# A change to a kernel

A Trainium2 kernel in raw Bass. Each change is traced through the code before it is run; then its result is given, and at the end why.

## The inputs

From the reference program:

~~~python
D_MODEL = 1024
BATCH = 1
SEQ = 256
DEPTH = 2
GRID_W = 64
CTX_LEN = 256
HEAD_DIM = 64
A_HEADS = 8
A_KV_HEADS = 2
ROPE_THETA = 10000.0
Q_BLOCK = 128
B_HEADS = 4
WIN_ROWS_MAX = 8
WIN_COLS = 16
C_CH = 256
C_SHORT = 3
C_POS_BANDS = 16
C_POS_DIM = 2 * C_POS_BANDS + 1
C_FILTER_HIDDEN = 64
C_DECAY_TARGET = 1e-2
C_FAST_DECAY = 0.3
C_SLOW_DECAY = 1.5
A_W = A_HEADS * HEAD_DIM
A_KV_W = A_KV_HEADS * HEAD_DIM
B_W = B_HEADS * HEAD_DIM
MIX_W = A_W + B_W + C_CH
A_Q0 = 0
A_K0 = A_Q0 + A_W
A_V0 = A_K0 + A_KV_W
B_Q0 = A_V0 + A_KV_W
B_K0 = B_Q0 + B_W
B_V0 = B_K0 + B_W
C0 = B_V0 + B_W
PROJ_W = C0 + 3 * C_CH
N_EXPERTS = 64
TOP_K = 8
N_GROUPS = 8
TOPK_GROUPS = 4
EXPERT_HIDDEN = 128
SHARED_HIDDEN = 256
ROUTED_SCALE = 2.5
DN_ALPHA = (2 * DEPTH) ** 0.25
DN_BETA = (8 * DEPTH) ** -0.25
LN_EPS = 1e-6
RMS_EPS = 1e-6
kernel_name = "hybrid_dit_gqa_natten_hyena_moe"
F32 = jnp.float32
~~~

The reference program's inputs, by name, type and shape:

~~~text
x: float32 [1, 256, 1024]
c: float32 [1, 1024]
ctx: float32 [1, 256, 1024]
c_ctx: float32 [1024]
ada_w: float32 [2, 1024, 6144]
ada_b: float32 [2, 6144]
w_in: float32 [2, 1024, 2304]
q_gain: float32 [2, 64]
k_gain: float32 [2, 64]
nat_rpb: float32 [2, 4, 15, 31]
hy_conv_w: float32 [2, 3, 768]
hy_conv_b: float32 [2, 768]
hy_f_w1: float32 [2, 33, 64]
hy_f_b1: float32 [2, 64]
hy_f_w2: float32 [2, 64, 64]
hy_f_b2: float32 [2, 64]
hy_f_w3: float32 [2, 64, 512]
hy_freq: float32 [2, 2, 64]
hy_skip: float32 [2, 256]
w_out: float32 [2, 1024, 1024]
ln1_g: float32 [2, 1024]
ln1_b: float32 [2, 1024]
router_w: float32 [2, 1024, 64]
router_b: float32 [2, 64]
exp_w1: float32 [2, 64, 1024, 128]
exp_w3: float32 [2, 64, 1024, 128]
exp_w2: float32 [2, 64, 128, 1024]
sh_w1: float32 [2, 1024, 256]
sh_w3: float32 [2, 1024, 256]
sh_w2: float32 [2, 256, 1024]
ln2_g: float32 [2, 1024]
ln2_b: float32 [2, 1024]
~~~

## The kernel

This version passes the check below. Parts that the changes do not touch are left out, as marked.

~~~python
import math
from contextlib import ExitStack
import concourse.bass as bass
import numpy as np
from concourse import mybir
F32 = mybir.dt.float32
BF16 = mybir.dt.bfloat16
F32R = mybir.dt.float32r
I32 = mybir.dt.int32
U32 = mybir.dt.uint32
ALU = mybir.AluOpType
ACT = mybir.ActivationFunctionType
AX = mybir.AxisListType
P = 128
DEPTH = 2
D = 1024
KD = D // P
SEQ = 256
# ... lines 19 to 32 left out
POS = 2 * BANDS + 1
FHID = 64
HALF = 512
TILES = 4
STREAMS = ((0, 1), (2, 3))
# ... lines 38 to 121 left out
for _n, _w in (("ident", P), ("cos", 2 * 32), ("sin", 2 * 32), ("iota", SEQ), ("iota_expert", 1), ("key_row", DEPTH * EXPERTS), ("key", DEPTH),
               ("starts", DEPTH * (EXPERTS + 1)),
               ("before8", 64), ("high", TILES), ("low", TOP_K), ("plus", 3), ("pick", 8)):
    CONST[_n] = (_at, _at + _w)
    _at += _w
CONST_W = _at
# ... lines 128 to 133 left out
def constants():
# ... lines 135 to 139 left out
    tab = np.zeros((P, CONST_W), np.float32)
    def put(a, table, name, v):
        a[:, table[name][0]:table[name][1]] = v
    put(tab, CONST, "ident", np.eye(P))
    put(tab, CONST, "cos", np.cos(ang).reshape(2, P, 32).transpose(1, 0, 2).reshape(P, 64))
    put(tab, CONST, "sin", np.sin(ang).reshape(2, P, 32).transpose(1, 0, 2).reshape(P, 64))
    put(tab, CONST, "iota", np.arange(SEQ))
# ... lines 147 to 149 left out
    put(tab, CONST, "key_row", keys.reshape(1, DEPTH * EXPERTS))
    tab[0:EXPERTS, CONST["key"][0]:CONST["key"][1]] = keys.T
    put(tab, CONST, "starts", np.concatenate([strip_starts(l) for l in range(DEPTH)]))
    put(tab, CONST, "iota_expert", np.arange(P)[:, None])
    g = np.arange(GROUPS)
    put(tab, CONST, "before8", (g[None, :] < g[:, None]).reshape(1, 64))
    put(tab, CONST, "high", np.arange(TILES)[None, :] * P * TOP_K + np.arange(P)[:, None] // 16 * 16 * TOP_K)
    put(tab, CONST, "low", np.arange(P)[:, None] % 16 * TOP_K + np.arange(TOP_K)[None, :] + 1)
    for h in (0, 1):
        for w in (0, 1):
            for v in (0, 1):
                tab[32 * (2 * w + h) + v, CONST["pick"][0] + 4 * h + 2 * w + v] = 1.0
    tab[2 * 32:4 * 32, CONST["plus"][0]] = 1.0
    tab[0:2 * 32, CONST["plus"][0] + 2] = 1.0
# ... lines 164 to 188 left out
    return {"tab": tab, "once": once, "dft": dft, "mask": np.ascontiguousarray(mask),
            "pos": np.ascontiguousarray(z), "decay": np.ascontiguousarray(both)}
# ... lines 191 to 226 left out
def plan():
# ... lines 228 to 240 left out
    for l in range(DEPTH):
# ... lines 242 to 255 left out
        for t in range(TILES)[2 if l else 0:]:
# ... lines 257 to 259 left out
        for t in range(TILES):
# ... lines 261 to 272 left out
        for i in range(n + PV_LAG):
# ... lines 274 to 276 left out
            if l == 0 and i in ADA_JOBS:
                jobs.add(("ada", ADA_JOBS.index(i)), "vector")
# ... lines 279 to 305 left out
        jobs.add(("pos", l), "vector")
# ... lines 307 to 319 left out
def last_job(it):
    kind, l = it[0], it[1]
    return {"mixc": ("yh", l, 1), "wo": ("wo", l, TILES - 1, 1),
            "win": (("q", l, TILES - 1), ("kv", l, TILES - 1), ("bqk", l, 3), ("c", l, 3), ("c", l, 5))[it[-1] if kind == "win" else 0]}[kind]
# ... lines 324 to 328 left out
def hybrid_backbone(nc, a, out, scratch):
# ... lines 330 to 334 left out
    with ExitStack() as ctx:
        def sb(name, cols, dt=F32, rows=P):
            return ctx.enter_context(nc.sbuf_tensor(name, [rows, cols], dt))
        def sem(name):
            return ctx.enter_context(nc.semaphore(name))
        X = sb("residual", TILES * D)[:, :].rearrange("p (t d) -> p t d", t=TILES)
        HN = sb("tokens_h", TILES * D)[:, :].rearrange("p (t d) -> p t d", t=TILES)
        HT = sb("features_h", KD * HALF)[:, :].rearrange("p (k t) -> p k t", k=KD)
        QKV = sb("qkv", TILES * D)[:, :].rearrange("p (t d) -> p t d", t=TILES)
        BQK_ = sb("b_qk", 4 * HALF)
# ... lines 345 to 355 left out
        TAB = sb("tab", CONST_W)
        GAIN = sb("gains", DEPTH * 2 * HEAD)[:, :].rearrange("p (l w d) -> p l w d", l=DEPTH, w=2)
        HYC = sb("hyena_columns", DEPTH * 26)[:, :].rearrange("p (l c) -> p l c", l=DEPTH)
# ... lines 359 to 365 left out
        SIL = sb("silu_a", HIDDEN)
        ACTV = sb("expert_act", HIDDEN)
        ACTT = sb("expert_act_T", P)
        CS = sb("cond", KD * 2)[:, :].rearrange("p (k v) -> p k v", k=KD)
        STAT = sb("stats", TILES * 12)[:, :].rearrange("p (t c) -> p t c", t=TILES)
        MV = sb("mean_var", TILES * 2)[:, :].rearrange("p (t c) -> p t c", t=TILES)
# ... lines 372 to 378 left out
        P8 = sb("choice_keys", TILES * 8)[:, :].rearrange("p (t j) -> p t j", t=TILES)
        G16 = sb("gate_parts", 3 * 2 * TOP_K, BF16)[:, :].rearrange("p (w t j) -> p w t j", w=3, t=2)
        G8 = sb("choice_gates", TILES * 8)[:, :].rearrange("p (t j) -> p t j", t=TILES)
        PSB = sb("slot_and_block", 4 * TILES * 8, I32)[:, :].rearrange("p (w c) -> p w c", w=4)
# ... lines 383 to 395 left out
        QN = HN[:, 0:3, :].rearrange("p t d -> p (t d)")[:, 0:4 * 640].rearrange("p (t h d) -> p t h d", t=4, h=10)
        MASK_SB = HN[:, 2, 512:1024].rearrange("p (t c) -> p t c", t=2)
        SQ = HN[:, 3, 0:640].rearrange("p (h d) -> p h d", h=10)
        RP = PT.rearrange("p s c -> p (s c)")[:, 0:640].rearrange("p (w h d) -> p w h d", w=2, h=10)
        P_ = (PB[:, 0, :], PB[:, 1, :], HN[:, 3, 0:HALF], HN[:, 3, HALF:D])
# ... lines 401 to 408 left out
        YSB = HN
        Y_REST = X[:, 0:2, :]
        Y_HIGH = [HN[:, s_, :].bitcast(BF16)[:, 1:2 * D:2] for s_ in (0, 1)]
        Y_MID = [X[:, s_, :].bitcast(BF16)[:, 1:2 * D:2] for s_ in (0, 1)]
        Y_LOW = [HN[:, 2 + s_, :].bitcast(BF16)[:, 0:D] for s_ in (0, 1)]
        RT = CP_[:, 0:12 * 256].rearrange("p (a c) -> p a c", a=12)
        SG = PB.rearrange("p s c -> p (s c)")[:, 0:2 * SHARED].rearrange("p (s c) -> p s c", s=2)
        SAW = MROW.rearrange("p s c -> p (s c)").rearrange("p (t c) -> p t c", t=TILES)
        GROW = KA0[:, :].bitcast(BF16)[:, 0:HALF].rearrange("p (s t) -> p s t", s=2)
        ST = PT.rearrange("p s c -> p (s c)")[:, 0:8 * P].rearrange("p (s h t) -> p s h t", s=4, h=2)
        ONE_S = [HN[:, s_, :].bitcast(BF16)[:, 0:TOP_K * P].rearrange("p (j c) -> p j c", j=TOP_K) for s_ in (0, 1)]
        ONE_B = [[HN[:, s_, :].bitcast(BF16)[:, TOP_K * P:TOP_K * (P + n)].rearrange("p (j c) -> p j c", j=TOP_K) for s_ in (0, 1)] for n in BLOCKS]
        ONE_X = [[HN[:, 2 + s_, :].bitcast(BF16)[:, 0:2 * TOP_K * n].rearrange("p (j w c) -> p j w c", j=TOP_K, w=2)
                  for s_ in (0, 1)] for n in BLOCKS]
        ONE_G = [X[:, g_, :].bitcast(BF16)[:, 0:3 * TOP_K * BLOCKS[1]].rearrange("p (j w c) -> p j w c", j=TOP_K, w=3)
# ... lines 424 to 430 left out
        CSP = [m[:, :].rearrange("p (k v) -> p k v", k=KD // 2) for m in (SIL, ACTT)]
# ... lines 432 to 434 left out
        FW3 = BQK_[0:FHID, 0:D].rearrange("p (l c) -> p l c", l=DEPTH)
        POS_SB = BQK_[0:POS, D:D + SEQ]
        FW1 = BQK_[0:POS, 1280:1280 + DEPTH * FHID].rearrange("p (l c) -> p l c", l=DEPTH)
        FW2 = BQK_[0:FHID, 1408:1408 + DEPTH * FHID].rearrange("p (l c) -> p l c", l=DEPTH)
        FCOL = BQK_[0:FHID, 1536:1536 + DEPTH * 4].rearrange("p (l c) -> p l c", l=DEPTH)
# ... lines 440 to 444 left out
        def const(name):
            return TAB[:, CONST[name][0]:CONST[name][1]]
# ... lines 447 to 455 left out
        def ada_home(at):
            if at < ADA_FRONT:
                return ADAW[:, at % ADA_RING]
            if at % 3 == 2:
                return QKV[:, :, 0:HALF]
            m = (CP_[:, 4 * C_CH:12 * C_CH], item(("mixc", 0))[:, 0:8 * SEQ])[at % 3]
            return m.rearrange("p (j c) -> p j c", j=4)
        def ada_arrived(at):
            if at < ADA_FRONT:
                return ada_in[at % ADA_RING], 16 * (at // ADA_RING + 1)
            return ada_in[at % 3], 16 * (ADA_FRONT // ADA_RING + (at - ADA_FRONT) // 3 + 1)
# ... lines 467 to 481 left out
        PS = [ctx.enter_context(nc.psum_tensor(f"bank{i}", [P, HALF], F32)) for i in range(8)]
# ... lines 483 to 491 left out
        consts_in = sem("consts_in")
        once_in = sem("once_in")
        filt2_in = sem("filter_decay_and_spectrum_in")
        filt_in = sem("filter_tables_in")
        x_in = sem("x_in")
# ... lines 497 to 521 left out
        h_ready = sem("h_ready")
        h_stored = sem("h_stored")
        qn_ready = sem("qk_normed")
        u_ready = sem("hyena_u_ready")
        yf_ready = sem("hyena_product_ready")
        pads_ready = sem("pads_ready")
        sums_inverted = sem("prob_sums_inverted")
        p_ready = sem("probs_ready")
        max_ready = sem("neg_max_ready")
        o_filled = sem("attention_product_done")
        o_read = sem("attention_output_ready")
        counts = sem("choice_then_counts_then_ends_ready")
        onehot = sem("block_then_slot_onehots_ready")
        onehot_b = sem("block_onehots_ready")
        logits = sem("router_logits_ready")
        logits_read = sem("router_logits_read")
        onehot_used = sem("onehots_used")
        list_ready = sem("block_list_ready")
        sg_ready = sem("shared_silu_ready")
        sb_ready = sem("shared_factor_ready")
# ... lines 542 to 548 stand in the diff
        idx_ready = sem("token_list_ready")
        gathered = [sem(f"choice_gathered{i}") for i in range(4)]
        choice_used = sem("choice_added")
        sums_ready = sem("routed_sums_ready")
        diag_ready = sem("gate_diagonals_ready")
        sum_read = sem("row_sums_read")
        moves = sem("index_waits_passed")
        shared_added = sem("shared_rows_added")
        y_sent = sem("expert_rows_in_dram")
        out_ready = sem("output_ready")
        out_sent = sem("output_sent")
        loop = [{n: sem(f"{n}_{l}") for n in (
            *(f"w13_in{i}" for i in range(RING_X[l])), *(f"w2_in{i}" for i in range(RING_X[l])),
            *(("y_out0", "y_out1", "y_out2", "y_out3") if l < DEPTH - 1 else ("rows_ready", "combined", "y_rest", "y_parts")),
            "x_in0", "x_in1", "x_in2", "x_in3", "indices_copied",
            "xT_ps", "xT_scalar", "xT_vector", "ab_ps", "silu", "act", "actT_ps", "actT", "y_ps", "y_scalar",
            "y_vector")} for l in range(DEPTH)]
        h_dram, y_dram, mod_dram = scratch
        y_rows = y_dram.rearrange("(t p j) d -> t p j d", p=P, j=TOP_K)
        block = ctx.enter_context(nc.Block())
        @block.sync
# ... lines 570 to 586 stand in the diff
                    sp.wait_ge(ada_used, at - ADA_RING + 1)
                elif at >= ADA_FRONT + 3:
                    sp.wait_ge(bank_filled, jobs.filled(("ada", (at - ADA_FRONT - 3) // 2)))
                load(ada_home(at), a["ada_w"][l].rearrange("(p k) (g j c) -> p k g j c", k=KD, g=ADA_GROUPS, j=4)[:, k, G],
                     ada_arrived(at)[0])
            def ring_load(n):
                it = items[n]
                if n >= RING:
                    sp.wait_ge(bank_filled, jobs.filled(last_job(items[n - RING])))
                if n == RING - 1:
                    sp.wait_ge(by_vector, jobs.of[("filK", DEPTH - 1, 1, 1)][2])
                if n >= RING and items[n - RING][0] == "win" and items[n - RING][2] == 4:
                    sp.wait_ge(by_vector, jobs.of[("yh", items[n - RING][1], 1)][2])
                if n >= RING and items[n - RING][0] == "mixc":
                    sp.wait_ge(bias_used, items[n - RING][1] + 1)
                s, kind, dst = ring_in[n % RING], it[0], ring(n)
                if kind == "win":
# ... lines 604 to 607 left out
                    for at, c, n_ in parts:
                        load(d[:, :, at:at + n_], w[:, :, c:c + n_], s, 32 // len(parts))
                elif kind == "mixc":
                    load(dst[:, 0:8 * SEQ], a["dft"], s)
                    load(dst[:, 8 * SEQ:16 * SEQ], a["rpb"][it[1]], s)
                elif kind == "wo":
# ... lines 614 to 616 left out
                    for s_ in (0, 1):
                        load(d[64 * s_:64 * s_ + 64, 0:4, :],
                             w[256 * s_:256 * s_ + 256, cols].rearrange("(c d) n -> d c n", c=4), s, 16)
                    load(d[:, 4:8, :], w[512:1024, cols].rearrange("(c p) n -> p c n", p=P), s, 16)
            def rows_back(l, n):
                full = FULL[l]
                g, j = divmod(2 * n, TOP_K)
                N = l * len(FULL[0]) * TOP_K // 2 + n
                if n >= len(YG):
                    sp.wait_ge(choice_used, N - len(YG) + 1)
                load(YG[N % 4], y_rows[full[g]][:, j:j + 2, :], gathered[N % 4])
            at = 0
            for l in range(DEPTH):
                last = item_at[("wo", l, 1)]
                if l:
                    pairs = len(FULL[l - 1]) * TOP_K // 2
                    sp.wait_ge(y_sent, l)
                    for n in range(pairs):
                        rows_back(l - 1, n)
                        if n in (6, 11):
# ... lines 637 to 645 stand in the diff
                    load(DFT0, a["dft"][:, 0:4 * SEQ], filt2_in)
                    load(ONCE_SB, a["once"], once_in)
                    at = 1
                while at <= last:
                    if l == 0 and items[at] == ("wo", 0, 0):
                        sp.wait_ge(bank_filled, jobs.filled(("yh", 0, 1)))
                        for k in range(ADA_BEFORE_WO):
                            ada_load(ADA_GROUPS, k)
                    ring_load(at)
                    at += 1
                    if l == 0 and at - 1 < ADA_GROUPS:
                        for k in range(KD):
                            ada_load(at - 1, k)
                    if l and items[at - 1][0] == "mixc":
                        sp.wait_ge(logits, l)
                        load(RW, a["router_w"][l].rearrange("(p k) e -> p k e", k=KD), router_in)
                if l == 0:
                    for n in range(ADA_GROUPS, DEPTH * ADA_GROUPS):
                        for k in range(ADA_BEFORE_WO if n == ADA_GROUPS else 0, KD):
                            ada_load(n, k)
                    sp.wait_ge(bank_filled, jobs.filled(("ada", len(ADA_JOBS) - 1)))
                    load(RW, a["router_w"][l].rearrange("(p k) e -> p k e", k=KD), router_in)
                sp.wait_ge(o_filled, pair_base[l] + len(units_of[l]) // 2)
                for m, name in ((0, "sh_w1"), (1, "sh_w3")):
                    load(SW13[:, m], a[name][l].rearrange("(p k) c -> p k c", k=KD), sw_in)
                load(SW2, a["sh_w2"][l].rearrange("(c p) n -> p c n", p=P), sw_in)
                L = loop[l]
                sp.wait_ge(bank_filled, jobs.filled(("wo", l, TILES - 1, 1)))
# ... lines 674 to 676 left out
                def send_w13(slot, e):
                    for m, name in ((0, "exp_w1"), (1, "exp_w3")):
                        load(expert_w13(slot)[:, m], a[name][l][e].rearrange("a (p k) h -> (a p) k h", k=KD), L[f"w13_in{slot}"])
                def send_w2(slot, e):
                    load(expert_w2(slot), a["exp_w2"][l][e].rearrange("a h d -> (a h) d"), L[f"w2_in{slot}"])
# ... lines 682 to 723 left out
            for n in range(2 * len(FULL[-1])):
                t, cols = FULL[-1][n // 2], slice(n % 2 * HALF, (n % 2 + 1) * HALF)
                sp.wait_ge(out_ready, n + 1)
                sp.dma_start(out[(t % 2) * P:(t % 2 + 1) * P, cols], X[:, t, cols]).then_inc(out_sent, 16)
            sp.wait_ge(out_sent, 2 * 16 * len(FULL[-1]))
        @block.tensor
        def _(pe):
            waited = {"scalar": by_scalar, "vector": by_vector}
            def start(name):
                was = jobs.before(name)
                if was:
                    pe.wait_ge(waited[was[0]], was[1])
                return bank(name)
            def read_out(name):
                _, who, n = jobs.of[name]
                pe.wait_ge(waited[who], n)
            def arrived(it):
                n = item_at[it]
                pe.wait_ge(ring_in[n % RING], ring_arrivals(n))
                return item(it)
            def ada(n, k):
                at, l, G = n * KD + k, n // ADA_GROUPS, n % ADA_GROUPS
                if k == 0 and n >= 2:
                    pe.wait_ge(ada_read, n - 1)
# ... lines 748 to 762 stand in the diff
                b = start(("ada", m))
                if first:
                    for j in range(4):
                        row = 12 * l + 4 * G + j
                        pe.matmul(b[32 * j:32 * j + 32, :], ident[:, row:row + 1].to_broadcast([P, 32]), ADAB,
                                  start=True, stop=False)
                for k in (2 * (m % 4), 2 * (m % 4) + 1):
                    at = ADA_FRONT + 2 * m + k % 2
                    pe.wait_ge(*ada_arrived(at))
                    for j in range(4):
                        mm = pe.matmul(b[32 * j:32 * j + 32, :], CSP[k // 4][:, k % 4, :], ada_home(at)[:, j, :],
                                       start=not first and k % 2 == 0, stop=k % 2 == 1)
                mm.then_inc(bank_filled, 1)
            ada_at = [KD]
            def ada_steps(many):
                for _ in range(many):
                    ada(*divmod(ada_at[0], KD))
                    ada_at[0] += 1
            def filter_layer(l, n):
                b = start((("fil1", "fil2")[n], l))
                if n == 0:
                    pe.matmul(b[0:FHID, 0:SEQ], FW1[:, l, :], POS_SB, start=True, stop=True).then_inc(bank_filled, 1)
                else:
                    pe.wait_ge(sin_out, l + 1)
                    pe.matmul(b[0:FHID, 0:SEQ], FW2[:, l, :], FH[l][0:FHID, 2, :], start=True, stop=True).then_inc(bank_filled, 1)
            def filter_rows(l):
                pe.wait_ge(sin_out, DEPTH + l + 1)
                for tt in (0, 1):
                    b = start(("fil3", l, tt))
                    pe.matmul(b[:, :], FH[l][0:FHID, 3, tt * P:(tt + 1) * P], FW3[:, l, :], start=True,
# ... lines 793 to 811 left out
            def stream_T(l, v, kk):
                b = start(("hT", l, 1, v, kk))
                for k in (0, 1):
                    for t in (0, 1):
                        mm = pe.transpose(b[:, (2 * k + t) * P:(2 * k + t + 1) * P], HN[:, 2 * v + t, 2 * kk + k:D:KD], ident)
                mm.then_inc(bank_filled, 1)
            def transposed_h(l, which, t, n):
                pe.wait_ge(h_ready, n)
                for h in (0, 1):
                    b = start(("hT", l, which, t, h))
                    for k in range(4):
                        mm = pe.transpose(b[:, k * P:(k + 1) * P], HN[:, t, 4 * h + k:D:KD], ident)
# ... lines 824 to 830 left out
                        pe.wait_ge(sum_read, 2 * (g - 1))
                    pe.wait_ge(diag_ready, g * TOP_K + j + 1)
                    for h in (0, 1):
                        mm = pe.matmul(SUM[g % 2][h][:, :], DIAG[:, (g * TOP_K + j) % DIAGONALS, :],
                                       YG[N % 4][:, j % 2, h * HALF:(h + 1) * HALF], start=j == 0, stop=j == TOP_K - 1)
                    if j % 2:
                        mm.then_inc(choice_used, 1)
            def keys_values(l, t, w):
                b = start(("kv", l, t))
                for k in range(KD):
                    mm = pe.matmul(b[:, :], HT[:, k, t * P:(t + 1) * P], w[:, k, :], start=k == 0, stop=k == KD - 1)
                mm.then_inc(bank_filled, 1)
            h_count = 0
            for l in range(DEPTH):
                full = FULL[l]
                if l:
# ... lines 847 to 867 stand in the diff
                    for kk in range(4):
                        if v > l and kk == 2:
                            ada(0, KD - 1)
                            columns(0)
                            break
                        stream_T(l, v, kk)
                    if l and v == 0:
                        read_out(("hT", l, 1, 0, 3))
                        pe.wait_ge(sum_read, 2 * (TILES - 1))
                        w = arrived(("win", l, 1)).rearrange("p (k c) -> p k c", k=KD)
                        keys_values(l, 0, w)
                        keys_values(l, 1, w)
                for kk in (2, 3):
                    read_out(("hT", l, 1, l, kk))
                w = arrived(("win", l, 0)).rearrange("p (k c) -> p k c", k=KD)
                for t in full:
# ... lines 884 to 903 left out
                for t in range(TILES)[2 if l else 0:]:
# ... lines 905 to 923 left out
                for t in range(TILES):
                    pe.wait_ge(qn_ready, TILES * l + t + 1)
# ... lines 926 to 967 left out
                for t in range(TILES):
# ... lines 969 to 1041 left out
                    t = full[g]
                    read_out(("hT", l, 2, t, 1))
                    if g == 0:
                        pe.wait_ge(router_in, 16 * (l + 1))
                    for k in range(KD):
                        mm = pe.matmul(O_BANK[1][:, g * EXPERTS:(g + 1) * EXPERTS], HT[:, k, t * P:(t + 1) * P], RW[:, k, :],
                                       start=k == 0, stop=k == KD - 1)
                    if t == full[-1]:
                        mm.then_inc(logits, 1)
                def shared_in(t):
                    b = start(("sh", l, t))
                    for k in range(KD):
                        mm = pe.matmul(b[:, :].rearrange("p (m c) -> p m c", m=2), HT[:, k, t * P:(t + 1) * P],
                                       SW13[:, :, k, :], start=k == 0, stop=k == KD - 1)
                    mm.then_inc(bank_filled, 1)
                for t in full[:-1]:
                    h_count += 1
# ... lines 1059 to 1065 stand in the diff
                    for k in range(KD):
                        mm = pe.matmul(O_BANK[0][:, :].rearrange("p (m c) -> p m c", m=2), HT[:, k, 0:P],
                                       SW13[:, :, k, :], start=k == 0, stop=k == KD - 1)
                    mm.then_inc(sh_ps, 1)
                h_count += 1
                transposed_h(l, 2, full[-1], h_count)
                route(len(full) - 1)
                shared_in(full[1])
                M16 = RT[:, 10, :].bitcast(BF16)
                NB16 = RT[:, 11, :].bitcast(BF16)
                pe.wait_ge(tables_ready, TABLES)
                pe.wait_ge(counts, 3 * l + 1)
                b = start(("count", l))
                for g in range(len(full)):
                    pe.matmul(b[0:EXPERTS, 0:1], M16[:, g * EXPERTS:(g + 1) * EXPERTS], table("ones")[:, 0:1],
                              start=g == 0, stop=g == len(full) - 1)
# ... lines 1082 to 1101 left out
                b = start(("pos", l))
# ... lines 1103 to 1144 left out
                if l < DEPTH - 1:
                    for g in range(EARLY):
                        act_transposed(g)
                    for g in range(TILES):
# ... lines 1149 to 1169 left out
                def tokens_T(u, first=False):
                    pe.wait_ge(L[f"x_in{u.slot()}"], u.turn() * 16 + 16)
# ... lines 1172 to 1266 left out
                pe.wait_ge(L["xT_vector"], more + (every + 1))
                pe.wait_ge(L["y_scalar"], more + every)
                pe.wait_ge(L["y_vector"], more + every)
                if not summed:
                    pe.wait_ge(sy_read, 2)
        @block.scalar
        def _(act):
            done = [0]
            steps = [0]
            def filled(name):
                act.wait_ge(bank_filled, jobs.filled(name))
                return bank(name)
            def drained(name, ins):
                done[0] += 1
                assert jobs.of[name][1:] == ("scalar", done[0]), name
                ins.then_inc(by_scalar, 1)
            def copy(dst, src, scale=None):
# ... lines 1284 to 1293 stand in the diff
                    act.wait_ge(modc_picked, 1)
                G = n % ADA_GROUPS
                nc.scalar.activation(MROW[:, n % 2, :], O_BANK[n % 2][:, :], ACT.Identity,
                                     bias=const("plus")[:, G:G + 1]).then_inc(ada_read, 1)
            def columns(l):
                if l:
                    b = filled(("columns", l))
                else:
                    act.wait_ge(modc_picked, 1)
                    b = O_BANK[1]
                last = copy(MODC[:, l].rearrange("p w v k -> p k w v"), b[:, 0:4 * KD].rearrange("p (k w v) -> p k w v", w=2, v=2))
                if l:
                    drained(("columns", l), last)
                else:
                    last.then_inc(modc_ready, 1)
            def sine(l, n):
                act.wait_ge(sin_arg, DEPTH * n + l + 1)
                nc.scalar.activation(FH[l][0:FHID, 2 + n, :], FH[l][0:FHID, 0, :], ACT.Sin).then_inc(sin_out, 1)
            for l in range(DEPTH):
                full = FULL[l]
                first = full[0] * P
                if l == 0:
# ... lines 1316 to 1318 left out
                    ada(0)
# ... lines 1320 to 1329 left out
                if l:
                    act.wait_ge(gates_ready, 1)
                    act.wait_ge(loop[0]["y_ps"], 2 * len(SEQUENCE[0]))
                    for m in range(TILES * TOP_K):
# ... lines 1334 to 1336 left out
                    act.wait_ge(choice_used, TILES * TOP_K // 2)
# ... lines 1338 to 1349 left out
                if l == 0:
                    ada(1)
                for t in range(TILES)[2 if l else 0:]:
                    drained(("kv", l, t), copy(QKV[:, t, 512:1024], filled(("kv", l, t))[:, :]))
                if l == 0:
                    ada(2)
# ... lines 1356 to 1361 left out
                for t in range(TILES):
# ... lines 1363 to 1414 left out
                base = TILES + (l * (TILES + len(FULL[0])))
                for g, t in enumerate(full):
                    act.wait_ge(h_ready, base + g + 1)
                    act.dma_start(h_dram[t * P:(t + 1) * P, :], HN[:, t, :]).then_inc(h_stored, 16)
# ... lines 1419 to 1429 left out
                if l < DEPTH - 1:
                    for i in (0, 1):
                        act.wait_ge(row_sent[i], 64)
                    for g, t in enumerate(full):
# ... lines 1434 to 1441 left out
                        if g < EARLY:
# ... lines 1443 to 1445 left out
                            if g:
                                drained(("sh", l, t), act.nop())
# ... lines 1448 to 1498 left out
        def _(dve):
# ... lines 1500 to 1534 left out
            def moments(tiles):
                for t in tiles:
                    for h in (0, 1):
                        free(dve.bn_stats(out=STAT[:, t, 6 * h:6 * h + 6], in_=X[:, t, h * HALF:(h + 1) * HALF]))
# ... lines 1539 to 1547 left out
            def normalise(tiles, out_):
                moments(tiles)
                for g, t in enumerate(tiles):
                    free(ts(out_[:, t, :], X[:, t, :], MV[:, t, 0:1], RS[:, g:g + 1].bitcast(F32),
                            ALU.subtract, ALU.mult))
                dve.wait_ge(vector_step, steps[0])
            def filter_args(l, n):
# ... lines 1555 to 1559 left out
                drained(name, ts(arg, b[0:FHID, 0:SEQ], FCOL[:, l, 2 * n:2 * n + 1], FCOL[:, l, 2 * n + 1:2 * n + 2],
                                 ALU.add, ALU.mult))
                link(ts(turns_, arg, 1.0 / (2 * math.pi), 12582912.0, ALU.mult, ALU.add))
                link(ts(turns_, turns_, 12582912.0, None, ALU.subtract))
                link(stt(arg, turns_, -6.28125, arg, ALU.mult, ALU.add))
                link(stt(arg, turns_, -(2 * math.pi - 6.28125), arg, ALU.mult, ALU.add))
                ts(arg, arg, 3.1415925, -3.1415925, ALU.min, ALU.max).then_inc(sin_arg, 1)
            def filter_rows(l):
                for t in (0, 1):
                    b = filled(("fil3", l, t))
                    drained(("fil3", l, t), tt(FT[l][:, t, :], b[:, :], DECAY[:, t, :], ALU.mult))
            def filter_sums(l):
                for t in (0, 1):
                    free(tt(FS[l][:, t, 0:C_CH], FT[l][:, t, 0:C_CH], FT[l][:, t, C_CH:2 * C_CH], ALU.add))
                    free(tt(FS[l][:, t, C_CH:2 * C_CH], FT[l][:, t, 0:C_CH], FT[l][:, t, C_CH:2 * C_CH], ALU.subtract))
                dve.wait_ge(vector_step, steps[0])
                dve.nop().then_inc(filt_ready, 1)
            def filter_spectrum(l):
                for m in (0, 1):
# ... lines 1579 to 1597 stand in the diff
                    filter_rows(l)
                for l in range(DEPTH):
                    filter_sums(l)
                for l in range(DEPTH):
                    filter_spectrum(l)
                dve.wait_ge(once_in, 16)
                dve.tensor_copy(TRI[:, :], ONCE_SB).then_inc(tables_ready, 1)
                dve.memset(SHARES[:, :], float(SHARE)).then_inc(tables_ready, 1)
                dve.memset(ACTV[:, :], 0.0).then_inc(tables_ready, 1)
                dve.wait_ge(small_in, 4 * 16)
                link(ts(GAIN[:, :, 0, :], GAIN[:, :, 0, :], HEAD ** -0.5, None, ALU.mult))
            for l in range(DEPTH):
                full = FULL[l]
                ns = len(full) // 2
                lo = full[0] * P
                batches = [full[i:i + len(full) // 2] for i in (0, len(full) // 2)]
                def post_norm(which, tiles):
                    moments(tiles)
                    dve.wait_ge(norm_in, 32 * (2 * l + which))
                    for t in tiles:
                        free(stt(X[:, t, :], X[:, t, :], MV[:, t, 0:1], LNB[:, 0, :], ALU.subtract, ALU.mult))
                    for g, t in enumerate(tiles):
                        dve.wait_ge(vector_step, steps[0] - (len(tiles) - 1))
                        free(stt(X[:, t, :], X[:, t, :], RS[:, g:g + 1].bitcast(F32), LNB[:, 1, :], ALU.mult, ALU.add))
                    dve.wait_ge(vector_step, steps[0])
                def mixed(g):
# ... lines 1624 to 1631 left out
                    def rms():
                        for h in (0, 1):
                            n = step(dve.bn_stats(out=STAT[:, t, 6 * h:6 * h + 6], in_=X[:, t, h * HALF:(h + 1) * HALF]))
# ... lines 1635 to 1644 left out
                    for h in (0, 1):
# ... lines 1646 to 1648 left out
                        n = step(stt(X[:, t, cols], X[:, t, cols], ALPHA, WOT[:, h, :], ALU.mult, ALU.add))
# ... lines 1650 to 1653 left out
                    n = step(stt(X[:, t, :], X[:, t, :], mu, LNB[:, 0, :], ALU.subtract, ALU.mult))
                    yield
                    dve.wait_ge(vector_step, n)
                    n = step(stt(X[:, t, :], X[:, t, :], y, LNB[:, 1, :], ALU.mult, ALU.add))
# ... lines 1658 to 1661 left out
                    n = step(stt(HN[:, t, :], X[:, t, :], mu, MODA[:, 1, v, :], ALU.subtract, ALU.mult))
                    yield
                    dve.wait_ge(vector_step, n)
                    stt(HN[:, t, :], HN[:, t, :], y, MODA[:, 0, v, :], ALU.mult, ALU.add).then_inc(h_ready, 1)
# ... lines 1666 to 1685 left out
                dve.nop().then_inc(pads_ready, 1)
                dve.wait_ge(by_scalar, jobs.of[("kv", l, TILES - 1)][2])
                for t in range(TILES):
                    h0 = 0 if t in full else 8
                    src = QKV[:, t, 0:640].rearrange("p (h d) -> p h d", h=10)[:, h0:10, :]
                    link(tt(SQ[:, h0:10, :], src, src, ALU.mult))
                    link(dve.tensor_reduce(SS[:, 10 * t + h0:10 * t + 10], SQ[:, h0:10, :], AX.X, ALU.add))
# ... lines 1693 to 1696 left out
                for t in range(TILES):
                    h0 = 0 if t in full else 8
                    n = 10 - h0
                    src = QKV[:, t, 0:640].rearrange("p (h d) -> p h d", h=10)
                    rs = RS[:, 10 * t + h0:10 * t + 10].bitcast(F32).unsqueeze(2).to_broadcast([P, n, HEAD])
                    link(tt(SQ[:, h0:10, :], src[:, h0:10, :], rs, ALU.mult))
# ... lines 1703 to 1706 left out
                    if t < 2:
                        link(g)
                        dve.nop().then_inc(qn_ready, 1)
# ... lines 1710 to 1722 left out
                    dve.wait_ge(qn_ready, TILES * l + t + 1)
# ... lines 1724 to 1728 left out
                for f, z in enumerate((*x0, *x1, *us)):
                    def w(i):
                        return HYC[:, l, 3 * f + i:3 * f + i + 1]
                    dve.wait_ge(by_scalar, jobs.of[("c", l, f)][2])
                    link(ts(z, CP[:, f, s0:2, 0:SEQ], w(0), HYC[:, l, 18 + f:19 + f], ALU.mult, ALU.add))
# ... lines 1734 to 1737 left out
                dve.nop().then_inc(u_ready, 1)
# ... lines 1739 to 1752 left out
                def long_conv():
                    for ct in (0, 1):
# ... lines 1755 to 1757 left out
                        link(stt(t1, us[ct], HYC[:, l, 24 + ct:25 + ct], y, ALU.mult, ALU.add))
# ... lines 1759 to 1771 left out
                for i in range(n + PV_LAG):
                    pair = (2 * i, 2 * i + 1) if i < n else ()
                    for u in pair:
# ... lines 1775 to 1782 left out
                        dve.tensor_reduce(NM[:, U % 4:U % 4 + 1], b[:, 0:nk], AX.X, ALU.max, negate=True).then_inc(max_ready, 1)
# ... lines 1784 to 1791 left out
                    if l == 0 and i in ADA_JOBS:
                        m = ADA_JOBS.index(i)
                        G, slot = m // 4, (m // 4 + 1) % 2
                        b = filled(("ada", m))
# ... lines 1796 to 1799 left out
                        if m % 4 == 0:
                            drained(("ada", m), ts(MROW[:, slot, :], b[:, :], const("plus")[:, G:G + 1], None, ALU.add))
                        else:
                            drained(("ada", m), tt(MROW[:, slot, :], MROW[:, slot, :], b[:, :], ALU.add))
                        if m % 4 == 3:
                            dve.nop().then_inc(ada_read, 1)
# ... lines 1806 to 1819 left out
                dve.nop().then_inc(bias_used, 1)
# ... lines 1821 to 1824 left out
                dve.wait_ge(h_ready, TILES + l * (TILES + len(FULL[0])) + len(full))
                dve.nop().then_inc(rows_used, 1)
                W_ = EXPERTS * len(full)
# ... lines 1828 to 1860 left out
                link(dve.tensor_reduce(rank, R(2).rearrange("p (g h) -> p g h", h=8), AX.X, ALU.add))
# ... lines 1862 to 1874 left out
                def gates_of_choices():
                    ws = NT[:, 0:nt]
                    link(dve.tensor_reduce(ws, R3(0), AX.X, ALU.add))
# ... lines 1878 to 1886 left out
                    if l < DEPTH - 1:
                        dve.nop().then_inc(gates_ready, 1)
# ... lines 1889 to 1902 left out
                def shared_act(g, t):
# ... lines 1904 to 1907 left out
                    dve.nop().then_inc(sa_ready, 1)
# ... lines 1909 to 1948 left out
                dve.nop().then_inc(list_ready, 1)
# ... lines 1950 to 1958 left out
                dve.nop().then_inc(list_ready, 1)
                full_at, jump = (R(1)[:, o:o + EXPERTS].unsqueeze(1).to_broadcast([P, nt, EXPERTS]) for o in (0, EXPERTS))
                b = filled(("pos", l))
                pos = b[:, 0:W_].rearrange("p (t e) -> p t e", t=nt)
                link(tt(R3(2), pos, full_at, ALU.is_ge))
                link(tt(R3(2), R3(2), jump, ALU.mult))
                drained(("pos", l), stt(R(2), b[:, 0:W_], 1.0, R(2), ALU.add, ALU.add))
# ... lines 1966 to 2002 left out
                dve.nop().then_inc(idx_ready, 1)
# ... lines 2004 to 2011 left out
                else:
# ... lines 2013 to 2015 left out
                    for g, t in enumerate(full):
                        for h in (0, 1):
# ... lines 2018 to 2025 left out
                            link(stt(X[:, t, cols], X[:, t, cols], ALPHA, PB[:, 1, :], ALU.mult, ALU.add))
# ... lines 2027 to 2094 left out
                if l == DEPTH - 1:
                    dve.wait_ge(modg_in, 32 * (2 * l + 2))
                    dve.wait_ge(norm_in, 32 * (2 * l + 2))
                    def finished(g):
# ... lines 2099 to 2110 left out
                        n = step(stt(X[:, t, :], X[:, t, :], ALPHA, MACC[:, t, :], ALU.mult, ALU.add))
                        yield
                        dve.wait_ge(vector_step, n)
                        for h in (0, 1):
                            n = step(dve.bn_stats(out=STAT[:, t, 6 * h:6 * h + 6], in_=X[:, t, h * HALF:(h + 1) * HALF]))
# ... lines 2116 to 2124 left out
                        for h in (0, 1):
                            cols = slice(h * HALF, (h + 1) * HALF)
                            n = step(stt(X[:, t, cols], X[:, t, cols], mu, LNB[:, 0, cols], ALU.subtract, ALU.mult))
                            yield
                            dve.wait_ge(vector_step, n)
                            stt(X[:, t, cols], X[:, t, cols], y, LNB[:, 1, cols], ALU.mult, ALU.add).then_inc(out_ready, 1)
# ... lines 2131 to 2141 left out
                for batch in ((0, 1), (2,), (3,)):
                    for t in batch:
# ... lines 2144 to 2148 left out
                        link(tt(X[:, t, :], X[:, t, :], MACC[:, t, :], ALU.add))
                    post_norm(2, batch)
                    normalise(batch, HN)
                    for t in batch:
                        dve.nop().then_inc(h_ready, 1)
                dve.nop().then_inc(rows_used, 1)
        @block.gpsimd
        def _(pool):
            def load(dst, src, s):
                pool.dma_start(dst, src).then_inc(s, 16)
            def row(src):
                return src.partition_broadcast(P)
            for h in (0, 1):
                pool.memset(CSP[h], 0.0).then_inc(zeroed, 1)
            pool.memset(ADAB, 0.0).then_inc(zeroed, 1)
            pool.wait_ge(zeroed, 3)
            load(ADAB[0:DEPTH * 12, :], a["ada_b"].rearrange("l (c n) -> (l c) n", n=HALF), small_in)
            load(GAIN[:, :, 0, :], a["q_gain"].partition_broadcast(P), small_in)
            load(GAIN[:, :, 1, :], a["k_gain"].partition_broadcast(P), small_in)
            load(RB, a["router_b"].partition_broadcast(P), small_in)
# ... lines 2169 to 2176 left out
            def shift_scale(l):
                for w in (0, 1):
                    for v in (0, 1):
                        load(MODA[:, w, v, :], part(l, 3 + w, v), moda_in)
            def gates(l, which):
                for v in (0, 1):
                    load(MODG[:, v, :], part(l, 3 * which - 1, v), modg_in)
            def norm_rows(l, which):
                load(LNB[:, 0, :], a[f"ln{which}_g"][l].partition_broadcast(P), norm_in)
                load(LNB[:, 1, :], a[f"ln{which}_b"][l].partition_broadcast(P), norm_in)
            for l in range(DEPTH):
# ... lines 2188 to 2190 left out
                load(MASK_SB, a["mask"], mask_in)
# ... lines 2192 to 2243 left out
                def gather(u, column, copies):
# ... lines 2245 to 2248 left out
                    nc.gpsimd.indirect_dma_start(
                        out=XG[:, v, :], out_offset=None, in_=h_dram,
                        in_offset=bass.IndirectOffsetOnAxis(ap=IDXB[:, v:v + 1].bitcast(U32), axis=0),
                        bounds_check=TILES * P - 1, oob_is_err=False).then_inc(L[f"x_in{v}"], 16)
                def scatter(u, column, copies):
# ... lines 2254 to 2259 left out
                    nc.gpsimd.indirect_dma_start(
                        out=y_dram, out_offset=bass.IndirectOffsetOnAxis(ap=IDYB[:, w:w + 1].bitcast(U32), axis=0),
                        in_=YSB[:, w, :], in_offset=None,
                        bounds_check=TILES * P * TOP_K - 1, oob_is_err=False).then_inc(L[f"y_out{w}"], 16)
# ... lines 2264 to 2295 left out
                pool.nop().then_inc(y_sent, 1)
                for w in range(UNROLL):
                    pool.wait_ge(L[f"x_in{w}"], in_n[w])
# ... lines 2299 to 2301 left out
def kernel(**inputs):
# ... lines 2303 to 2309 left out
    arrays["x"], arrays["ctx"] = x["x"][0], x["ctx"][0]
    arrays["cond"] = np.stack([x["c_ctx"], x["c"][0]], -1).reshape(P, KD, 2)
    taps = columns(x["hy_conv_w"].transpose(0, 1, 2), 6)
    arrays["hyc"] = np.concatenate([taps.transpose(0, 1, 3, 2).reshape(P, L, 18), columns(x["hy_conv_b"], 6),
                                    columns(x["hy_skip"], 2)], -1)
    arrays["f_w1"] = x["hy_f_w1"].transpose(1, 0, 2)
    arrays["f_w2"] = x["hy_f_w2"].transpose(1, 0, 2)
    arrays["f_w3"] = x["hy_f_w3"].transpose(1, 0, 2)
    arrays["f_col"] = np.stack([x["hy_f_b1"], x["hy_freq"][:, 0], x["hy_f_b2"], x["hy_freq"][:, 1]], -1).transpose(1, 0, 2)
# ... lines 2319 to 2332 left out
    scratch = (nc.dram_tensor("scratch_h", (TILES * P, D), F32).ap(),
               nc.dram_tensor("scratch_y", (TILES * P * TOP_K, D), F32).ap(),
# ... lines 2335 to 2338 left out
~~~

## The check

Each version is built for the chip and then run in the instruction-level simulator with its race detector on. The run must end, and the outputs must be finite and agree with the reference within bounds. A version can fail by a data race, a semaphore race, a deadlock, NaN or inf, wrong values, a read of memory that it has not written, or a refusal by the build. The simulator fills memory that was never written with NaN and refuses most reads of bytes that still belong to an earlier tile. The race detector takes semaphore waits and drains, with what follows from them, as order. Queue order serves between TensorE's matmuls and transposes, except in the row-tile case below; on another engine it does not order a compute instruction's write after an earlier compute instruction's read, whatever the distance. It also counts as data races, when nothing orders them, two engines on one PSUM bank and 32-partition quadrant, reads included; two matmuls from different row tiles of one tiling mode into one bank and quadrant; and two Pool instructions in which different Q7 cores both read or both write the same 16 partitions, the cores being counted from each operand's start partition. A wait on an engine's compute instruction covers its earlier compute instructions. Most reads of SBUF or PSUM bytes last written under another tensor's name are refused, padding included.

## Change 1, to the kernel above

~~~diff
--- before.py
+++ after.py
@@ -542,7 +542,7 @@
         sh_ps = sem("shared_products_done")
         sy_read = sem("shared_outputs_read")
         sa_ready = sem("shared_act_ready")
-        sw_in = sem("shared_weights_in")
+        sw_in = sem("latents_then_shared_weights_in")
         zeroed = sem("conditions_bias_and_gathered_rows_zeroed")
         gates_ready = sem("choice_gates_ready")
         onehot_g = sem("gate_onehots_ready")
@@ -570,17 +570,10 @@
         def _(sp):
             def load(dst, src, s, inc=16):
                 sp.dma_start(dst, src).then_inc(s, inc)
-            load(TAB[:, :], a["tab"], consts_in)
-            load(CS, a["cond"], consts_in)
-            load(HYC, a["hyc"], consts_in)
-            load(POS_SB, a["pos"], filt_in)
-            load(FW1, a["f_w1"], filt_in)
-            load(FW2, a["f_w2"], filt_in)
-            load(FCOL, a["f_col"], filt_in)
-            load(FW3, a["f_w3"], filt_in)
-            for t in range(TILES):
-                src = a["ctx"] if t < 2 else a["x"]
-                load(X[:, t, :], src[(t % 2) * P:(t % 2 + 1) * P, :], x_in)
+            def stream_load(v):
+                src = (a["ctx"], a["x"])[v]
+                for t in STREAMS[v]:
+                    load(X[:, t, :], src[(t % 2) * P:(t % 2 + 1) * P, :], sw_in if v else x_in)
             def ada_load(n, k):
                 at, l, G = n * KD + k, n // ADA_GROUPS, n % ADA_GROUPS
                 if ADA_RING <= at < ADA_FRONT:
@@ -637,9 +630,9 @@
                             ring_load(at)
                             at += 1
                 else:
-                    ada_load(0, 0)
-                    ada_load(0, 1)
-                    for k in range(2, KD):
+                    for k in range(KD):
+                        if k in (2, 3):
+                            stream_load(k - 2)
                         ada_load(0, k)
                     ring_load(0)
                     load(DECAY, a["decay"], filt2_in)
@@ -748,15 +741,15 @@
                 if k == 0 and n == 1:
                     pe.wait_ge(modc_ready, 1)
                 b = O_BANK[n % 2]
-                if k == 0:
+                pe.wait_ge(*ada_arrived(at))
+                if k == KD - 1:
                     pe.wait_ge(small_in, 4 * 16)
                     for j in range(4):
                         row = 12 * l + 4 * G + j
                         pe.matmul(b[32 * j:32 * j + 32, :], ident[:, row:row + 1].to_broadcast([P, 32]), ADAB,
-                                  start=True, stop=False)
-                pe.wait_ge(*ada_arrived(at))
+                                  start=False, stop=False)
                 for j in range(4):
-                    mm = pe.matmul(b[32 * j:32 * j + 32, :], CSP[k // 4][:, k % 4, :], ada_home(at)[:, j, :], start=False, stop=k == KD - 1)
+                    mm = pe.matmul(b[32 * j:32 * j + 32, :], CSP[k // 4][:, k % 4, :], ada_home(at)[:, j, :], start=k == 0, stop=k == KD - 1)
                 mm.then_inc(ada_used, 1)
             def ada_job(m):
                 l, G, first = 1, m // 4, m % 4 == 0
@@ -847,21 +840,21 @@
                     for g in range(TILES):
                         sum_rows(g)
                 if l == 0:
-                    pe.wait_ge(consts_in, 3 * 16)
-                    pe.wait_ge(filt_in, 5 * 16)
-                    filter_layer(0, 0)
-                    filter_layer(1, 0)
+                    pe.wait_ge(consts_in, 2 * 16)
                     pe.wait_ge(silu_c, 2)
                     ada(0, 0)
                     ada(0, 1)
+                    pe.wait_ge(filt_in, 6 * 16)
+                    filter_layer(0, 0)
+                    filter_layer(1, 0)
+                    ada(0, 2)
                     filter_layer(0, 1)
                     filter_layer(1, 1)
-                    ada(0, 2)
                     ada(0, 3)
-                    ada(0, 4)
                 for v in (0, 1):
                     h_count += 2
                     if l == 0 and v == 1:
+                        ada(0, 4)
                         ada(0, 5)
                         ada(0, 6)
                     pe.wait_ge(h_ready, h_count)
@@ -1059,7 +1052,7 @@
                     transposed_h(l, 2, t, h_count)
                 for g in range(len(full) - 1):
                     route(g)
-                pe.wait_ge(sw_in, 48 * (l + 1))
+                pe.wait_ge(sw_in, 2 * 16 + 48 * (l + 1))
                 if l == DEPTH - 1:
                     shared_in(full[0])
                 else:
@@ -1284,10 +1277,18 @@
                 if scale is None:
                     return nc.scalar.activation(dst, src, ACT.Copy)
                 return nc.scalar.activation(dst, src, ACT.Copy, scale=scale)
-            act.wait_ge(consts_in, 3 * 16)
+            act.dma_start(CS, a["cond"]).then_inc(consts_in, 16)
+            act.dma_start(TAB[:, :], a["tab"]).then_inc(consts_in, 16)
+            act.dma_start(POS_SB, a["pos"]).then_inc(filt_in, 16)
+            act.dma_start(FW1, a["f_w1"]).then_inc(filt_in, 16)
+            act.dma_start(FCOL, a["f_col"]).then_inc(filt_in, 16)
+            act.wait_ge(consts_in, 2 * 16)
             act.wait_ge(zeroed, 2)
             for h in (0, 1):
                 nc.scalar.activation(CSP[h][:, :, 0:2], CS[:, 4 * h:4 * h + 4, :], ACT.Silu).then_inc(silu_c, 1)
+            act.dma_start(FW2, a["f_w2"]).then_inc(filt_in, 16)
+            act.dma_start(FW3, a["f_w3"]).then_inc(filt_in, 16)
+            act.dma_start(HYC, a["hyc"]).then_inc(filt_in, 16)
             def ada(n):
                 act.wait_ge(ada_used, KD * (n + 1))
                 if n == 2:
@@ -1579,19 +1580,17 @@
                     for cs in (0, 1):
                         b = filled(("filK", l, m, cs))
                         drained(("filK", l, m, cs), dve.tensor_copy(KF[:, l, m, cs, :], b[:, 0:C_CH]))
-            dve.wait_ge(consts_in, 3 * 16)
-            dve.wait_ge(filt_in, 5 * 16)
+            dve.wait_ge(consts_in, 2 * 16)
+            dve.wait_ge(filt_in, 6 * 16)
             filter_args(0, 0)
             filter_args(1, 0)
-            dve.wait_ge(x_in, 4 * 16)
-            normalise((0, 1), HN)
-            for t in (0, 1):
-                dve.nop().then_inc(h_ready, 1)
+            for v in (0, 1):
+                dve.wait_ge(sw_in if v else x_in, 2 * 16)
+                normalise(STREAMS[v], HN)
+                for t in STREAMS[v]:
+                    dve.nop().then_inc(h_ready, 1)
             filter_args(0, 1)
             filter_args(1, 1)
-            normalise((2, 3), HN)
-            for t in (2, 3):
-                dve.nop().then_inc(h_ready, 1)
             def filters_and_tables():
                 dve.wait_ge(filt2_in, 2 * 16)
                 for l in range(DEPTH):
~~~

### Trace

1. Hunks in order.
 - The `sw_in` label changes.
 - Sync drops the loads of TAB, CS, HYC, the five filter tables and X. It gains `stream_load(v)`: X tiles 0,1 on `x_in`, tiles 2,3 on `sw_in`.
 - `stream_load(0)` and `stream_load(1)` sit before `ada_load(0,2)` and `ada_load(0,3)`.
 - PE `ada`: the bias matmuls and the `small_in` wait move from k=0 to k=7, and `start=k == 0` moves to the weight matmuls, in O_BANK[n % 2].
 - PE prologue: `consts_in` 32, ada 0,1, `filt_in` 96, first filter layers, ada 2, second filter layers, ada 3. ada(0,4) moves to v=1.
 - PE's shared wait becomes 32+48(l+1).
 - ScalarE issues eight table DMAs.
 - DVE waits 32/96, normalises both streams, then runs `filter_args(.,1)`.

2. Load counts. `consts_in` receives cond and tab: 2·16=32, and each printed wait asks 32. `filt_in` receives pos, f_w1, f_col, f_w2, f_w3, hyc: 6·16=96, and both waits ask 96. Each is a full total, so no partial fill of several DMAs can satisfy it. `x_in` gets two loads and is waited at 32. Any wait on these names in the omitted lines cannot be seen.

3. Can `sw_in` be met by different increments? DVE waits for 32 with v=1. The shared-weight loads are issued only after `sp.wait_ge(o_filled, pair_base[l] + ...)`. Attention output needs projections of transposed HN, and PE's transposes wait `h_ready` 4, which DVE raises after passing its `sw_in` wait. So the next 48 cannot arrive before that wait passes. For l=0 PE asks 32+48=80, the total of 2+3 loads. For l=1 it asks 128, the total of 2+3+3. The layer-1 loads sit behind layer 1's `o_filled`, and layer 1 starts from rows that follow layer 0's routing, so 80 cannot be reached by layer-1 increments.

4. Who writes each moved operand before its first read?
 - CS: ScalarE waits `consts_in` 32 before the Silu.
 - TAB: PE waits 32 before using `ident`, DVE waits 32, and ScalarE's `const("plus")` read follows its own 32.
 - POS_SB, FW1, FW2, FW3: PE waits 96 before `filter_layer(0, 0)`.
 - FCOL and HYC: DVE waits 96.
 - Does ScalarE read HYC without a wait on `filt_in`? Its `sine` waits `sin_arg`, which DVE raises only after 96, so even a later unseen read follows.
 The destinations are SBUF slices, the sources match in shape, and fp32 goes to fp32 with no cast. ScalarE may start HWDGE DMAs, as `act.dma_start(h_dram...)` does.

5. Accumulation in O_BANK[0]. At k=0, j=0..3 each write 32 partitions with start=True. The Trainium skill's PSUM page says the clear covers the 2 KiB bank by the written 32-partition quadrants, so j=1 does not clear j=0's bits. For k=1..6 start=False adds. At k=7 the bias matmul uses start=False, stop=False and adds, then the weight matmul adds with stop=True. The bias enters once per n; all 512 columns had their bits set at k=0. For n=2 the `ada_read` wait stays at k=0, ahead of the clearing matmul; for n=1 so does `modc_ready`. ADAB is read at k=7 after `small_in` 64, and the pool loaded it after `zeroed` 3.

6. CSP at k=0 no longer has the `small_in` wait in front. Its writers are the pool memsets and the Silu. ScalarE waits `zeroed` 2 and PE waits `silu_c` 2, so both writers precede. `ada_arrived(at)` stands before each use of ADAW.

7. Bank interleaving. `filter_layer(.,0)` now falls inside the open ada group. Could its bank be O_BANK[0]? The bank plan is omitted. The earlier order already ran fil2 for both layers and the v=0 transposes inside that group, and the front ada jobs lie outside the plan with their own `ada_used` count. The planned order fil1, fil1, fil2, fil2, hT keeps its sequence on PE, so `jobs.filled` numbers hold. DVE drains fil1 twice, then fil2 twice, in the same order, so the drain count also holds.

8. Deadlock around the prologue. PE ada(0,0) and ada(0,1) need ScalarE's Silu, which needs its own two DMAs and `zeroed`; neither needs PE. ScalarE next issues the last three tables without waiting. PE gets 96 and fills fil1; DVE reads it and raises `sin_arg` 2; ScalarE's sines raise `sin_out`. PE's ada(0,2) needs the third ada load, issued after `stream_load(0)`. DVE then waits on X loads. Sync issues `stream_load(1)` after at most ada loads 0..2; a ring wait there could ask only for early ada steps, and steps 0,1 run independently of X. DVE's normalise needs nothing from PE, so fil2 waits in its bank until both streams are normalised, then is read. A transpose waiting on a fil2 bank merely waits longer.

9. ada(0,4) now runs after the v=0 transposes. Could sync's later ada loads be stuck behind it and starve DVE? X and all tables are already issued by then. The loads after ada 7 (DECAY, ONCE) are needed by `filters_and_tables`, which comes after the fil2 reads. `ada_used` still rises in order 0,1,2,3,4,5,6,7, so sync's ring waits keep their meaning. Where ScalarE's omitted lines put its drains cannot be read; PE's order of jobs against ada(0,7) is as before.

10. DVE neighbours. The two normalises are now adjacent and share RS[:, 0:2]. The first ends with `dve.wait_ge(vector_step, steps[0])`, and its reads are `free(...)` steps, so they are complete before the second writes RS. `filter_args(l,1)` rewrites FH row 0, read earlier by `sine(l,0)`: the fil2 bank is filled only after PE's `sin_out` l+1, so that read is done. After `filter_args(1,1)` the final unstepped `ts` has no normalise behind it. `filter_rows(l)` uses fil3, which follows `sin_out` DEPTH+l+1 and so `sin_arg`.

11. BQK_ reuse: the later b_qk copies overwrite FCOL and FW3. Those projections follow the transposes; DVE's fil2 read feeds `sin_arg`, `sin_out` and `filter_rows` on PE. The precise place of `filter_rows` on PE is omitted, but its relation to the b_qk jobs is not changed by the diff.

12. Weighing. No printed line leads to a failure. The riskiest new access is DVE's read of X tiles 2,3 on the shared `sw_in`, closed by `sp.wait_ge(o_filled, ...)` before the next increments; next is the bias added at the end, closed by `start=k == 0`. What remains is a stale count or an alias in omitted lines. The forecast is a pass.

Verdict before the run: it passes the check (chance of passing: 87 in 100).

### Result

The version passed the check. It also gave the right result on a Trainium2 chip.

## Why change 1 passed

A near version failed with a semaphore race:

~~~text
SemaphoreRace: DVE (I-16589) waits for semaphore $104 x_in >= 32, which can be met by SP (I-54) (incremented it to 16), SP (I-55) (incremented it to 32) and also by SP (I-57) (incremented it to 48), SP (I-58) (incremented it to 64): on hardware the wait may pass after either.
~~~

From that version to this one:

~~~diff
--- before.py
+++ after.py
@@ -543,5 +543,5 @@
         sy_read = sem("shared_outputs_read")
         sa_ready = sem("shared_act_ready")
-        sw_in = sem("shared_weights_in")
+        sw_in = sem("latents_then_shared_weights_in")
         zeroed = sem("conditions_bias_and_gathered_rows_zeroed")
         gates_ready = sem("choice_gates_ready")
@@ -574,5 +574,5 @@
                 src = (a["ctx"], a["x"])[v]
                 for t in STREAMS[v]:
-                    load(X[:, t, :], src[(t % 2) * P:(t % 2 + 1) * P, :], x_in)
+                    load(X[:, t, :], src[(t % 2) * P:(t % 2 + 1) * P, :], sw_in if v else x_in)
             def ada_load(n, k):
                 at, l, G = n * KD + k, n // ADA_GROUPS, n % ADA_GROUPS
@@ -1053,5 +1053,5 @@
                 for g in range(len(full) - 1):
                     route(g)
-                pe.wait_ge(sw_in, 48 * (l + 1))
+                pe.wait_ge(sw_in, 2 * 16 + 48 * (l + 1))
                 if l == DEPTH - 1:
                     shared_in(full[0])
@@ -1586,5 +1586,5 @@
             filter_args(1, 0)
             for v in (0, 1):
-                dve.wait_ge(x_in, 2 * 16 * (v + 1))
+                dve.wait_ge(sw_in if v else x_in, 2 * 16)
                 normalise(STREAMS[v], HN)
                 for t in STREAMS[v]:
~~~

The easiest place to break is the split of the residual load in two. DVE now normalises tiles 0,1 before tiles 2,3 need to have arrived, so each wait must identify its own two DMAs. `load(X[:, t, :], ..., sw_in if v else x_in)` leaves exactly two increments on `x_in`, and `dve.wait_ge(sw_in if v else x_in, 2 * 16)` asks for all 32.

The near version put all four loads on `x_in` and waited `2 * 16 * (v + 1)`. The message says that `x_in >= 32` can be met by I-54 and I-55, and also by I-57 and I-58, which nothing holds back until the wait passes or the first two have landed. These are likely the context pair and the latent pair.

The rule comes from the message and from the Trainium skill's DMA page: engines finish independently, so a later DMA's increments can fill an earlier DMA's count.

Reusing `sw_in` is safe because the next increments come only after `sp.wait_ge(o_filled, ...)`. Attention needs rows that DVE normalises after its `sw_in` wait. PE's count absorbs the extra pair: `2 * 16 + 48 * (l + 1)` gives 80, then 128, both full totals. The moved bias is sound too: `start=k == 0` clears each written quadrant once, and the k = 7 bias adds.

The trace in hindsight. The forecast was right. Step 3 decided it, with step 2's full totals: `x_in` 32, and `sw_in` 32, 80 and 128, which recount correctly. The pass settles, for the simulator, step 7's doubt about the bank of `filter_layer(.,0)`, where the bank plan is left out, and steps 9 and 11, whose ScalarE drains and `filter_rows` placement are also left out. Step 10 leans on left-out lines for the writes of `RS` and for the buffer that `filter_args` uses. The chip run gave the right result; the near version on a chip is not run.

To carry over. When one group of DMA loads is split so that a consumer may start after the first part, check that each wait equals the full total of all increments that can have been issued by then, leaving out those ordered after the increments it counts. If a semaphore is borrowed for one part, check what holds its next increments back and that every later wait adds the borrowed count.
